# A change to a kernel

A Trainium2 kernel in raw Bass. Each change is traced through the code before it is run; then its result is given, and at the end why.

## The inputs

From the reference program:

~~~python
D_MODEL = 1024
BATCH = 1
SEQ = 2048
DEPTH = 1
DEC_BATCH = 8
DEC_SEQ = 8
PAST_LEN = 4096
PAGE_SIZE = 128
D_CONV = D_MODEL // 2
CONV_WIDTH = 3
N_HEADS = 8
HEAD_DIM = 64
N_KV_HEADS = 2
GROUP = N_HEADS // N_KV_HEADS
D_ATT = N_HEADS * HEAD_DIM
D_KV = N_KV_HEADS * HEAD_DIM
N_IDX_HEADS = 8
IDX_DIM = 64
TOPK_MAX = 256
Q_BLOCK = 128
EPS = 1e-6
NEG = -1e30
IN_SIZES = (D_CONV, D_CONV, D_CONV, D_CONV, D_ATT, D_KV, D_KV, D_ATT,
            N_IDX_HEADS * IDX_DIM, IDX_DIM, N_IDX_HEADS, D_MODEL, D_MODEL)
D_IN = sum(IN_SIZES)
kernel_name = "hybrid_conv_dsa_gated_decode_step"
_drawn_inputs = setup_inputs
def setup_inputs(seed: int = 0) -> dict:
    key = jax.random.key(seed)
    ks = jax.random.split(key, 16)
    n_pages = PAST_LEN // PAGE_SIZE
    used = DEC_BATCH * n_pages
    n_phys = used + max(1, used // 4)
    f = jnp.float32
    x_prompt = jax.random.normal(ks[0], (BATCH, SEQ, D_MODEL), f)
    x_sample = jax.random.normal(ks[1], (DEC_BATCH, DEC_SEQ, D_MODEL), f)
    cache_k = jax.random.normal(ks[2], (DEPTH, n_phys, PAGE_SIZE, N_KV_HEADS, HEAD_DIM), f)
    cache_v = jax.random.normal(ks[3], (DEPTH, n_phys, PAGE_SIZE, N_KV_HEADS, HEAD_DIM), f)
    cache_kidx = jax.random.normal(ks[4], (DEPTH, n_phys, PAGE_SIZE, IDX_DIM), f)
    state_conv = jax.random.normal(ks[5], (DEPTH, DEC_BATCH, CONV_WIDTH - 1, D_CONV), f)
    page_table = jax.random.permutation(ks[6], n_phys)[:used].reshape(DEC_BATCH, n_pages).astype(jnp.int32)
    norm_gain = 1.0 + 0.1 * jax.random.normal(ks[7], (DEPTH, D_MODEL), f)
    w_in = jax.random.normal(ks[8], (DEPTH, D_MODEL, D_IN), f) * D_MODEL ** -0.5
    conv_w = jax.random.normal(ks[9], (DEPTH, CONV_WIDTH, D_CONV), f) * CONV_WIDTH ** -0.5
    w_up_conv = jax.random.normal(ks[10], (DEPTH, D_CONV, D_MODEL), f) * D_CONV ** -0.5
    w_up_attn = jax.random.normal(ks[11], (DEPTH, D_ATT, D_MODEL), f) * D_ATT ** -0.5
    w_out = jax.random.normal(ks[12], (DEPTH, D_MODEL, D_MODEL), f) * D_MODEL ** -0.5
    final_gain = 1.0 + 0.1 * jax.random.normal(ks[13], (D_MODEL,), f)
    return {"x_prompt": x_prompt, "x_sample": x_sample, "cache_k": cache_k, "cache_v": cache_v,
            "cache_kidx": cache_kidx, "state_conv": state_conv, "page_table": page_table,
            "norm_gain": norm_gain, "w_in": w_in, "conv_w": conv_w, "w_up_conv": w_up_conv,
            "w_up_attn": w_up_attn, "w_out": w_out, "final_gain": final_gain}
def setup_inputs(seed=0):
    import zlib
    import numpy as np
    out = dict(_drawn_inputs(seed))
    spreads = {}
    factors = {}
    for name, (base, spread) in spreads.items():
        noise = np.random.default_rng([zlib.crc32(name.encode()), seed]).standard_normal(out[name].shape)
        drawn = base * np.exp(spread * noise) if base else spread * noise
        out[name] = __import__('jax').numpy.asarray(drawn.astype(out[name].dtype))
    for name, factor in factors.items():
        out[name] = (out[name] * factor).astype(out[name].dtype)
    return out
~~~

## The kernel

This version passes the check below. Parts that the changes do not touch are left out, as marked.

~~~python
from contextlib import ExitStack, contextmanager
import concourse.bass as bass
from concourse import mybir
F32 = mybir.dt.float32
I32 = mybir.dt.int32
ALU = mybir.AluOpType
ACT = mybir.ActivationFunctionType
AX_X = mybir.AxisListType.X
D = 1024
S = 2048
DB, DT = 8, 8
ST = DB * DT
DC = 512
NH, HD, NKV = 8, 64, 2
G = NH // NKV
NI, ID = 8, 64
PAGE, NPAGE = 128, 32
PAST = PAGE * NPAGE
TOPK = 256
EPS = 1e-6
P = 128
KC = D // P
NT = S // P
BAND = 512
NBAND = S // BAND
TPB = BAND // P
# ... lines 27 to 30 left out
ISCALE = float(NI) ** -0.5
# ... lines 32 to 34 left out
KVW = 2 * NKV * HD
IKW = ID + NI
class Named:
    pass
class Chain:
    def __init__(self, eng, sem):
        self.eng, self.sem, self.n = eng, sem, 0
    def done(self, ins):
        ins.then_inc(self.sem, 1)
        self.n += 1
        self.eng.wait_ge(self.sem, self.n)
class Stage:
    def __init__(self, nc, ctx, name):
        self.nc, self.ctx, self.name, self.sems = nc, ctx, name, []
    def sb(self, name, shape, dt=F32):
        return self.ctx.enter_context(self.nc.sbuf_tensor(f"{self.name}_{name}", shape, dt))
    def psum(self, name, shape):
        return self.ctx.enter_context(self.nc.psum_tensor(f"{self.name}_{name}", shape, F32))
    def sem(self, name):
        self.sems.append(self.ctx.enter_context(self.nc.semaphore(f"{self.name}_{name}")))
        return self.sems[-1]
# ... lines 56 to 62 left out
def refined_rstd(nc, v, ms, tmp, rstd, std):
    v.done(nc.vector.reciprocal(rstd, std))
    v.done(nc.vector.tensor_tensor(tmp, rstd, rstd, ALU.mult))
    v.done(nc.vector.tensor_tensor(tmp, tmp, ms, ALU.mult))
    v.done(nc.vector.tensor_scalar(tmp, tmp, -0.5, 1.5, ALU.mult, ALU.add))
    v.done(nc.vector.tensor_tensor(rstd, rstd, tmp, ALU.mult))
def stage_constants(nc, c):
    with ExitStack() as ctx:
        m = Stage(nc, ctx, "const")
        iotas, cleared, made = m.sem("iotas"), m.sem("cleared"), m.sem("made")
        keys = m.sb("keys", [P, S], I32)
        with m.round() as block:
            @block.gpsimd
            def _(pool):
                nc.gpsimd.memset(c.ident[:], 0.0).then_inc(cleared, 1)
                nc.gpsimd.iota(keys[:], [[1, S]], base=0, channel_multiplier=-1).then_inc(iotas, 1)
                pool.wait_ge(cleared, 1)
                nc.gpsimd.affine_select(out=c.ident[:], in_=c.ident[:], compare_op=ALU.not_equal, fill=1.0,
                                        base=0, pattern=[[-1, P]], channel_multiplier=1).then_inc(made, 1)
            @block.vector
            def _(dve):
                dve.wait_ge(iotas, 1)
                nc.vector.tensor_copy(c.keypos[:], keys[:]).then_inc(made, 1)
# ... lines 86 to 110 stand in the diff
        k_out = a["new_k_prompt"].rearrange("l b (t p) h d -> (l b t) p (h d)", p=P)
        v_out = a["new_v_prompt"].rearrange("l b (t p) h d -> (l b t) p (h d)", p=P)
        i_out = a["new_kidx_prompt"].rearrange("l b (t p) d -> (l b t) p d", p=P)
        with m.round() as block:
            @block.sync
            def _(sp):
                sp.dma_start(gain[:], a["norm_gain"][0:1, :].to_broadcast([P, D])).then_inc(weights, 16)
                sp.dma_start(wkv[:], win[:, :, O_K:O_K + KVW]).then_inc(weights, 16)
# ... lines 119 to 132 stand in the diff
                        sp.wait_ge(evacuated, t + 1)
                        _, ko, vo, io = dram(t)
# ... lines 135 to 242 stand in the diff
                    a["new_kidx_sample"].rearrange("l b t d -> (l b t) d"))
        tiles(1, ST, sample_dram, lambda t: (c.xsT[:], c.ksT[:], c.iksT[:], c.vs[:], c.iws[:]))
# ... lines 245 to 252 stand in the diff
        m = Stage(nc, ctx, "attn")
        qT = m.sb("qT", [P, 2, 2, 4, BAND])
        q_idx = m.sb("q_idx", [P, NI, P])
        q_att = m.sb("q_att", [P, NH, P])
        work = m.sb("work", [P, 2 * S])
        acc = work[:, 0:S]
        relu = work[:, S:2 * S].rearrange("p (n k) -> p n k", k=512)
        bias_h = relu
        prob = m.sb("prob", [P, 2, S])
        bias = m.sb("bias", [P, S])
        w_q = [x.rearrange("p (k n) -> p k n", k=KC) for x in (work[:], prob[:].rearrange("p s k -> p (s k)"))]
        probT = m.sb("probT", [P, 2, 4, P])
        later = m.sb("later", [P, P])
        att = m.sb("att", [P, NH * HD])
        attT = m.sb("attT", [P, 4, P])
        w_rest = m.sb("w_rest", [P, 2, KC, P])
        rest = m.sb("rest", [P, 3, 512])
        best = m.sb("best", [P, 8])
# ... lines 271 to 274 left out
        ps_s = m.psum("ps_s", [P, 4, 512])
        ps_p = m.psum("ps_p", [P, 2, 4, P])
        ps_o = m.psum("ps_o", [P, NH * HD])
        ps_r = m.psum("ps_r", [P, 512])
        (loaded, projected, kept, q_staged, next_staged, scored, rectified, summed, scaled,
         multiplied, biased, maxed, exped, turned, turned_kept, weighted, normalised, att_turned,
         att_kept, stored, rest_done, rest_kept, own) = [m.sem(n) for n in (
            "loaded", "projected", "kept", "q_staged", "next_staged", "scored", "rectified", "summed",
            "scaled", "multiplied", "biased", "maxed", "exped", "turned", "turned_kept",
            "weighted", "normalised", "att_turned", "att_kept", "stored", "rest_done", "rest_kept", "own")]
        w_in = [m.sem(f"w_in{s}") for s in range(2)]
        rest_stored = [m.sem(f"rest_stored{s}") for s in range(3)]
# ... lines 287 to 290 left out
        def project():
            with m.round() as block:
                @block.sync
                def _(sp):
                    for j, col in enumerate((O_IQ, O_Q)):
                        sp.dma_start(w_q[j], win[:, :, col:col + NH * HD]).then_inc(w_in[j], 16)
                    sp.wait_ge(kept, 1)
                    for g in (R_C, R_U):
                        sp.dma_start(rest_out[g].rearrange("n p t -> p n t")[:, :, 0:LEAD],
                                     zeros[:].rearrange("p (n t) -> p n t", t=LEAD)
                                     ).then_inc(stored, 16)
                    sp.wait_ge(stored, 32)
                    for j in range(2):
                        sp.wait_ge(w_in[j], 16)
                @block.tensor
                def _(pe):
                    for g in range(8):
                        if g % 4 == 0:
                            pe.wait_ge(w_in[g // 4], 16)
                        if g >= 4:
                            pe.wait_ge(projected, g - 3)
                        for k in range(KC):
                            last = nc.tensor.matmul(ps_s[:, g % 4, :], w_q[g // 4][:, k, (g % 4) * P:(g % 4 + 1) * P],
                                                    c.xnT[:, k, 0:BAND], start=(k == 0), stop=(k == KC - 1))
                        last.then_inc(loaded, 1)
                @block.scalar
                def _(act):
                    for g in range(8):
                        act.wait_ge(loaded, g + 1)
                        nc.scalar.activation(qT[:, 0, g // 4, g % 4, :], ps_s[:, g % 4, :], ACT.Copy,
                                             scale=1.0 if g < 4 else QSCALE).then_inc(projected, 1)
                @block.vector
                def _(dve):
                    v = Chain(dve, own)
                    nc.vector.memset(zeros[:], 0.0).then_inc(kept, 1)
                    nc.vector.memset(q_idx[:], 0.0)
                    nc.vector.memset(q_att[:], 0.0)
                    v.done(nc.vector.tensor_scalar(later[:], c.keypos[:, 0:P], 0.0, MASKED, ALU.is_gt, ALU.mult))
        def key_chunks(tokens):
            return [(k, min(512, tokens - k)) for k in range(0, tokens, 512)]
        def tile(T):
            b, i = divmod(T, TPB)
            fresh = T < NT
# ... lines 334 to 339 left out
            ahead = [O_IQ + i * P, O_Q + i * P] if b + 1 < NBAND else []
            done = sum(REST_LOADS[:T])
            quarters = [divmod(q, 4) for q in range(done, done + REST_LOADS[T])]
            loads = ahead + [GROUPS[g] + n * P for g, n in quarters]
# ... lines 344 to 350 left out
            with m.round() as block:
                @block.sync
                def _(sp):
                    def load(j):
                        sp.dma_start(w_rest[:, j % 2], win[:, :, loads[j]:loads[j] + P]
                                     ).then_inc(w_in[j % 2], 16)
                    for j in range(min(2, len(loads))):
                        load(j)
# ... lines 359 to 374 left out
                def _(act):
# ... lines 376 to 389 left out
                    def keep_rest(n):
                        for step in slot(n):
# ... lines 392 to 397 left out
                            if r is None:
                                nc.scalar.activation(qT[:, (b + 1) % 2, j, i, :], ps_r[:], ACT.Copy, scale=QSCALE if j else 1.0).then_inc(rest_kept, 1)
# ... lines 400 to 409 left out
                    for h in range(NH):
# ... lines 411 to 416 left out
                        for ch in range(before):
                            j = h * before + ch
                            act.wait_ge(turned, j + 1)
# ... lines 420 to 428 left out
                    if fresh:
                        if before:
                            act.wait_ge(multiplied, N)
                        for hh in range(2):
                            for kv in range(NKV):
                                nc.scalar.activation(q_att[kv * 64:kv * 64 + 64, kv * G + hh:kv * G + G:2, :],
                                                     qT[hh * 64:hh * 64 + 64, b % 2, 1, 2 * kv:2 * kv + 2,
                                                        i * P:(i + 1) * P], ACT.Copy).then_inc(next_staged, 1)
                    if T + 1 < NT:
                        nb, ni = divmod(T + 1, TPB)
                        act.wait_ge(rest_kept, len(items))
                        for hh in range(2):
                            half = slice(hh * 64, hh * 64 + 64)
                            nc.scalar.activation(q_idx[half, hh::2, :], qT[half, nb % 2, 0, :, ni * P:(ni + 1) * P],
                                                 ACT.Copy).then_inc(q_staged, 1)
                    if before:
                        act.wait_ge(att_turned, 1)
                        nc.scalar.activation(attT[:], ps_p[:, 0], ACT.Copy).then_inc(att_kept, 1)
                @block.vector
                def _(dve):
# ... lines 449 to 466 left out
                    def bias_head(h):
                        if h >= 2:
                            dve.wait_ge(turned, (h - 1) * before)
# ... lines 470 to 479 left out
                        nc.vector.tensor_scalar(negmax[:, h:h + 1], negmax[:, h:h + 1], -1.0, None,
                                                ALU.mult).then_inc(maxed, 1)
# ... lines 482 to 500 left out
                    if before:
# ... lines 502 to 504 left out
                        nc.vector.tensor_tensor(att[:].rearrange("p (h d) -> p h d", d=HD),
                                                ps_o[:].rearrange("p (h d) -> p h d", d=HD),
                                                rowsum[:].unsqueeze(2).to_broadcast([P, NH, HD]),
                                                ALU.mult).then_inc(normalised, 1)
                @block.tensor
                def _(pe):
# ... lines 511 to 537 left out
                    def transpose(h, ch):
                        j = h * before + ch
                        if j >= 2:
                            pe.wait_ge(turned_kept, j - 1)
                        for u in range(att_keys[ch][1] // P):
                            last = nc.tensor.transpose(ps_p[:, j % 2, u, :],
                                                       prob[:, h % 2, ch * 512 + u * P:ch * 512 + (u + 1) * P],
                                                       c.ident[:])
                        last.then_inc(turned, 1)
                    def weigh(h, ch):
                        j = h * before + ch
                        kv = h // G
                        pe.wait_ge(turned_kept, j + 1)
                        for u in range(att_keys[ch][1] // P):
                            t = ch * 4 + u
                            last = nc.tensor.matmul(ps_o[:, h * HD:(h + 1) * HD], probT[:, j % 2, u, :],
                                                    c.v[:, t * P + kv * HD:t * P + (kv + 1) * HD],
                                                    start=(t == 0), stop=(t == T - 1))
                        last.then_inc(weighted, 1)
# ... lines 557 to 575 left out
                    if before:
                        pe.wait_ge(normalised, 1)
                        pe.wait_ge(turned_kept, N)
                        for n in range(4):
                            last = nc.tensor.transpose(ps_p[:, 0, n, :], att[:, n * P:(n + 1) * P], c.ident[:])
                        last.then_inc(att_turned, 1)
# ... lines 582 to 584 left out
KEYS = PAST + ST
# ... lines 586 to 591 left out
        k.rows = m.sb("rows", [P, DB], I32)
# ... lines 593 to 610 left out
def sample_scores(nc, c, a, o):
    (rows, table, ints, step8, low, same_t, same_b, later, newpos, slopes) = (
        o.rows, o.table, o.ints, o.step8, o.low, o.same_t, o.same_b, o.later, o.newpos, o.slopes)
    sel, spread, iq_bd, q_bd, iw_rows, bias = o.sel, o.spread, o.iq_bd, o.q_bd, o.iw_rows, o.bias
    with ExitStack() as ctx:
        m = Stage(nc, ctx, "sidx")
        kidx = m.sb("kidx", [P, DB, TPR * ID])
        with ExitStack() as inner:
# ... lines 619 to 622 left out
            (tabled, loaded, stored, spread_in, ready, rowed, gathered, projected, kept, own) = [w.sem(n) for n in (
                "tabled", "loaded", "stored", "spread_in", "ready", "rowed", "gathered", "projected", "kept", "own")]
            win = a["w_in"].rearrange("l (k p) n -> (l p) k n", p=P)
            with w.round() as block:
# ... lines 627 to 664 left out
                def _(pe):
                    pe.wait_ge(loaded, 32)
                    for g in range(8):
                        for k in range(KC):
                            last = nc.tensor.matmul(ps[:, g, :], wq[:, g // 4, k, (g % 4) * P:(g % 4 + 1) * P],
                                                    c.xsT[:, k, :], start=(k == 0), stop=(k == KC - 1))
                    last.then_inc(projected, 1)
                @block.scalar
                def _(act):
                    act.wait_ge(projected, 1)
                    nc.scalar.activation(qs[:, 0], ps[:, 0:4, :], ACT.Copy)
                    nc.scalar.activation(qs[:, 1], ps[:, 4:8, :], ACT.Copy, scale=QSCALE).then_inc(kept, 1)
                @block.vector
                def _(dve):
# ... lines 679 to 693 left out
                    for h in range(NH):
                        v.done(nc.vector.tensor_scalar(slopes[:, h, :], same_t[0:ST, :], SLOPES[h], None, ALU.mult))
                    for b in range(DB):
                        v.done(nc.vector.tensor_scalar(spread[:, b, :], slopes[:].rearrange("p h t -> p (h t)"),
                                                       same_b[0:ST, b:b + 1], None, ALU.mult))
# ... lines 699 to 701 left out
                    dve.wait_ge(kept, 1)
                    for par in range(2):
                        for hh in range(2):
                            dst = iq_bd[par * 64:par * 64 + 64, :, par * 64:par * 64 + 64]
                            v.done(nc.vector.tensor_copy(
                                dst.rearrange("d b (n i t) -> d i n b t", i=2, t=DT)[:, hh],
                                qs[hh * 64:hh * 64 + 64, 0].rearrange("d n (b t) -> d n b t", t=DT)))
                    for kv in range(NKV):
                        for hh in range(2):
                            dst = q_bd[kv * 64:kv * 64 + 64, :, kv * 32:kv * 32 + 32]
                            v.done(nc.vector.tensor_copy(
                                dst.rearrange("d b (n i t) -> d i n b t", i=2, t=DT)[:, hh],
                                qs[hh * 64:hh * 64 + 64, 1, 2 * kv:2 * kv + 2].rearrange("d n (b t) -> d n b t", t=DT)))
# ... lines 715 to 719 left out
        ps_t = m.psum("ps_t", [P, 2, 4, P])
        ps_i = m.psum("ps_i", [P, 2, 512])
        ps_s = m.psum("ps_s", [ST, 2, 2, 512])
        (turned, kept, scored, rectified, summed, read, positioned, own, rest_done, rest_kept) = [m.sem(n) for n in (
            "turned", "kept", "scored", "rectified", "summed", "read", "positioned", "own", "rest_done", "rest_kept")]
        w_loaded = [m.sem(f"w_loaded{s}") for s in range(2)]
        rest_stored = [m.sem(f"rest_stored{s}") for s in range(4)]
# ... lines 727 to 731 left out
        with m.round() as block:
            @block.tensor
            def _(pe):
                def turn(g):
                    ch, b = items[g]
                    if g >= 2:
                        pe.wait_ge(kept, g - 1)
                    for u in range(4):
                        t = (ch * 4 + u) * 2
                        last = nc.tensor.transpose(ps_t[:, g % 2, u, :], kidx[:, b, t * ID:(t + 2) * ID], c.ident[:])
                    last.then_inc(turned, 1)
                def score_of(g):
# ... lines 744 to 746 left out
                    if ch < 4:
                        pe.wait_ge(kept, g + 1)
# ... lines 749 to 753 left out
                def sum_heads(g):
# ... lines 755 to 758 left out
                    if ch < 4:
                        for par in range(2):
                            half = slice(par * 64, par * 64 + 64)
                            last = nc.tensor.matmul(ps_s[:, ch % 2, par, :], sel[half, b, :], relu[half, g % 2, :],
                                                    start=(b == 0), stop=(b == DB - 1))
                    else:
                        last = nc.tensor.matmul(ps_s[:, 0, 0, 0:ST], sel[0:64, b, :], relu[0:64, g % 2, 0:ST],
                                                start=(b == 0), stop=(b == DB - 1))
                    last.then_inc(summed, 1)
                turn(0)
                for g in range(len(items)):
                    if g + 1 < 4 * DB:
                        turn(g + 1)
# ... lines 772 to 776 left out
            def _(act):
                for g in range(4 * DB):
                    act.wait_ge(turned, g + 1)
                    if g >= 2:
                        act.wait_ge(scored, g - 1)
                    nc.scalar.activation(keysT[:, g % 2, :], ps_t[:, g % 2].rearrange("p u k -> p (u k)"),
                                         ACT.Copy).then_inc(kept, 1)
            @block.vector
            def _(dve):
                v = Chain(dve, own)
                def rectify(g):
# ... lines 788 to 790 left out
                    if g >= 2:
                        dve.wait_ge(summed, g - 1)
                    nc.vector.tensor_scalar(relu[0:n, g % 2, 0:width], ps_i[0:n, g % 2, 0:width], 0.0,
                                            iw_rows[0:n, b:b + 1], ALU.max, ALU.mult).then_inc(rectified, 1)
                def collect(ch):
                    dve.wait_ge(summed, (ch + 1) * DB)
                    if ch == 4:
                        v.done(nc.vector.tensor_tensor(score[:, PAST:KEYS], ps_s[:, 0, 0, 0:ST], later[:], ALU.add))
                        return
                    by_key = score[:, 0:PAST].rearrange("r (p v q) -> r q v p", v=TPR // 2, q=2)
                    for par in range(2):
                        last = nc.vector.tensor_copy(by_key[:, par, ch * 4:ch * 4 + 4, :],
                                                     ps_s[:, ch % 2, par, :].rearrange("r (v p) -> r v p", p=P))
                    last.then_inc(read, 1)
                for g in range(len(items)):
                    rectify(g)
                    if g >= DB and g % DB == 1:
# ... lines 808 to 814 stand in the diff
            def _(pool):
                nc.gpsimd.iota(kpos[:], [[1, PAST]], base=-PAST, channel_multiplier=0).then_inc(positioned, 1)
            @block.sync
            def _(sp):
                def load(j):
                    g, n = loads[j]
                    sp.dma_start(w_rest[:, j % 2], win[:, :, GROUPS[g] + n * P:GROUPS[g] + (n + 1) * P]
                                 ).then_inc(w_loaded[j % 2], 16)
                load(0)
                load(1)
                for i, (j, ch) in enumerate(steps):
                    (g, n), (t0, width) = loads[j], CHUNKS[ch]
                    sp.wait_ge(rest_kept, i + 1)
                    sp.dma_start(rest_out[g][n][:, LEAD + t0:LEAD + t0 + width], rest[:, i % 4, 0:width]
                                 ).then_inc(rest_stored[i % 4], 16)
                    if ch == len(CHUNKS) - 1 and j + 2 < len(loads):
                        load(j + 2)
# ... lines 832 to 834 left out
            def _(pe):
                for i, (j, ch) in enumerate(steps):
# ... lines 837 to 840 left out
                    for k in range(KC):
                        x = c.xnT[:, k, ch * 512:(ch + 1) * 512] if ch < NBAND else c.xsT[:, k, :]
                        last = nc.tensor.matmul(ps_i[:, i % 2, 0:CHUNKS[ch][1]], w_rest[:, j % 2, k, :], x,
                                                start=(k == 0), stop=(k == KC - 1))
                    last.then_inc(rest_done, 1)
            @block.scalar
            def _(act):
                for i, (j, ch) in enumerate(steps):
# ... lines 849 to 852 left out
                    nc.scalar.activation(rest[:, i % 4, 0:width], ps_i[:, i % 2, 0:width], ACT.Copy
                                         ).then_inc(rest_kept, 1)
            @block.vector
            def _(dve):
# ... lines 857 to 860 left out
                v.done(nc.vector.tensor_scalar(bias[:], score[:], TAKEN, -BIG, ALU.not_equal, ALU.mult))
# ... lines 862 to 866 left out
                v.done(nc.vector.scalar_tensor_tensor(bias[:, PAST:KEYS], later[:], BIG / -MASKED,
                                                      bias[:, PAST:KEYS], ALU.mult, ALU.add))
def sample_attend(nc, c, a, o):
    rows, spread, q_bd, bias, attT = o.rows, o.spread, o.q_bd, o.bias, o.attT
    with ExitStack() as ctx:
        m = Stage(nc, ctx, "satt")
        R = NH * DT
# ... lines 874 to 885 left out
        ps_t = m.psum("ps_t", [P, 2, 4, P])
        ps_s = m.psum("ps_s", [R, 2, 512])
        ps_p = m.psum("ps_p", [P, 2, 8, R])
        ps_o = m.psum("ps_o", [R, P])
        ps_f = m.psum("ps_f", [HD, R])
        (indexed, staged, turned, kept, multiplied, moved, maxed, exped, p_turned, p_kept, weighted,
         normalised, att_turned, att_kept, stored, own) = [m.sem(n) for n in (
            "indexed", "staged", "turned", "kept", "multiplied", "moved", "maxed", "exped", "p_turned", "p_kept",
            "weighted", "normalised", "att_turned", "att_kept", "stored", "own")]
        k_in = [m.sem(f"k_in{u}") for u in range(2)]
        v_in = [m.sem(f"v_in{u}") for u in range(2)]
# ... lines 897 to 899 left out
        def pair(i):
            with m.round() as block:
                @block.gpsimd
                def _(pool):
                    pool.wait_ge(indexed, 1)
                    for dst, src, sems in ((keys, k_src, k_in), (values, v_src, v_in)):
                        for u in range(2):
                            pool.indirect_dma_start(dst[:, u].rearrange("p v d -> p (v d)"), None, src,
# ... lines 908 to 914 left out
                def _(pe):
                    pe.wait_ge(staged, 2)
                    def turn(u, ch):
                        g = u * NC + ch
                        if ch == 0:
                            pe.wait_ge(k_in[u], 16)
                        if g >= 2:
                            pe.wait_ge(kept, g - 1)
                        for n in range(4):
                            last = nc.tensor.transpose(ps_t[:, g % 2, n, :], keys[:, u, ch * 4 + n, :], c.ident[:])
                        last.then_inc(turned, 1)
                    def scores(u, ch):
# ... lines 927 to 929 left out
                        if ch < NC:
                            pe.wait_ge(kept, u * NC + ch + 1)
# ... lines 932 to 938 left out
                    def p_turn(u, q):
# ... lines 940 to 942 left out
                        if q < 4:
                            for n in range(8):
                                v = q * 8 + n
                                last = nc.tensor.transpose(ps_p[:, g % 2, n, :], prob[:, u, v * P:(v + 1) * P],
                                                           c.ident[0:R, 0:R])
                        else:
                            last = nc.tensor.transpose(ps_p[0:ST, g % 2, 0, :], prob[:, u, PAST:KEYS], c.ident[0:R, 0:R])
                        last.then_inc(p_turned, 1)
                    def weigh(u, q):
# ... lines 952 to 957 left out
                        if q < 4:
                            for n in range(8):
                                v = q * 8 + n
                                last = nc.tensor.matmul(ps_o[:], probT[:, g % 2, n, :], values[:, u, v, :],
                                                        start=(v == 0), stop=False)
                        else:
                            last = nc.tensor.matmul(ps_o[:], probT[0:ST, g % 2, 0, :], c.vs[:], start=False, stop=True)
                        last.then_inc(weighted, 1)
# ... lines 966 to 972 left out
                    for u in range(2):
# ... lines 974 to 982 left out
                        nc.tensor.transpose(ps_f[:], att[:, u, :], c.ident[0:R, 0:R]).then_inc(att_turned, 1)
                @block.scalar
                def _(act):
                    nc.scalar.activation(q_st[:], q_bd[:, bass.ds(i * 2, 2), :], ACT.Copy).then_inc(staged, 1)
                    nc.scalar.activation(spread_st[:], spread[:, bass.ds(i * 2, 2), :], ACT.Copy).then_inc(staged, 1)
# ... lines 988 to 991 left out
                    for u in range(2):
                        for ch in range(NC):
                            g = u * NC + ch
                            act.wait_ge(turned, g + 1)
                            if g >= 2:
                                act.wait_ge(multiplied, (g - 2) // NC * (NC + 1) + (g - 2) % NC + 1)
                            nc.scalar.activation(keysT[:, g % 2, :], ps_t[:, g % 2].rearrange("p u k -> p (u k)"),
                                                 ACT.Copy).then_inc(kept, 1)
                    exp(0)
                    exp(1)
                    for u in range(2):
                        for q in range(5):
# ... lines 1004 to 1007 left out
                            if q < 4:
                                nc.scalar.activation(probT[:, g % 2], ps_p[:, g % 2], ACT.Copy).then_inc(p_kept, 1)
                            else:
                                nc.scalar.activation(probT[0:ST, g % 2, 0, :], ps_p[0:ST, g % 2, 0, :],
                                                     ACT.Copy).then_inc(p_kept, 1)
                        act.wait_ge(att_turned, u + 1)
                        dst = attT[:].rearrange("d h (b t) -> d h b t", t=DT)[:, :, bass.ds(i * 2 + u, 1), :]
                        nc.scalar.activation(dst, ps_f[:].rearrange("d (h t) -> d h t", t=DT).unsqueeze(2),
                                             ACT.Copy).then_inc(att_kept, 1)
                    act.wait_ge(att_kept, 2)
                @block.vector
                def _(dve):
                    v = Chain(dve, own)
                    nc.vector.tensor_copy(row_ids[:], rows[:, bass.ds(i * 2, 2)]).then_inc(indexed, 1)
                    for u in range(2):
# ... lines 1023 to 1031 left out
                        nc.vector.tensor_scalar(negmax[:, u:u + 1], negmax[:, u:u + 1], -1.0, None,
                                                ALU.mult).then_inc(maxed, 1)
                    for u in range(2):
# ... lines 1035 to 1037 left out
                        for kv in range(NKV):
                            r = slice(kv * 32, kv * 32 + 32)
                            last = nc.vector.tensor_scalar(att[r, u, :], ps_o[r, kv * HD:(kv + 1) * HD],
                                                           rowsum[r, u:u + 1], None, ALU.mult)
                        last.then_inc(normalised, 1)
# ... lines 1043 to 1049 left out
def stage_merge(nc, a):
    with ExitStack() as ctx:
# ... lines 1052 to 1070 left out
        st = m.sb("st", [P, 2, 8])
        ps_u = m.psum("ps_u", [P, 4, 512])
        ps_y = m.psum("ps_y", [P, 2, D])
        (weights, next_in, az_acted, z_acted, ga_acted, gc_acted, gated, convolved, outs, x_in, upped, taken,
         merged_n, out_done, added, squared, meaned, rooted, finished, own, own_act) = [m.sem(n) for n in (
            "weights", "next_in", "az_acted", "z_acted", "ga_acted", "gc_acted", "gated", "convolved", "outs", "x_in",
            "upped", "taken", "merged_n", "out_done", "added", "squared", "meaned", "rooted", "finished", "own", "own_act")]
        stored = [m.sem(f"stored{s}") for s in range(2)]
        both = gates[:].rearrange("p (h n) t -> p h n t", h=2)
# ... lines 1080 to 1105 left out
        with m.round() as block:
            @block.sync
            def _(sp):
# ... lines 1109 to 1111 left out
                sp.dma_start(gain[:], a["final_gain"].rearrange("(a d) -> a d", a=1).to_broadcast([P, D])).then_inc(weights, 16)
# ... lines 1113 to 1128 left out
        def band(width, x_src, y_dst, following, sample=False, last=False):
            rows = min(width, P)
            nt = width // rows
            with m.round() as block:
                @block.sync
                def _(sp):
                    sp.dma_start(x[0:rows, 0:nt, :], x_src).then_inc(x_in, 16)
# ... lines 1136 to 1197 left out
                def _(dve):
# ... lines 1199 to 1214 left out
                    nc.vector.tensor_tensor(attn[:, :, 0:width], attn[:, :, 0:width], silu[:, :, 0:width],
                                            ALU.mult).then_inc(gated, 1)
                    for n in range(KC):
# ... lines 1218 to 1227 left out
                        elif n == 5:
                            dve.wait_ge(z_acted, 1)
                            nc.vector.tensor_tensor(conv[:, :, 0:width], conv[:, :, 0:width], y_conv,
                                                    ALU.mult).then_inc(convolved, 1)
                        dve.wait_ge(upped, n + 1)
                        dve.wait_ge(ga_acted, n // 2 + 1)
                        nc.vector.tensor_tensor(merged[:, n, 0:width], ps_u[:, n % 4, 0:width],
                                                gates[:, KC + n, 0:width], ALU.mult).then_inc(taken, 1)
                    for n in range(KC):
# ... lines 1237 to 1240 left out
                        nc.vector.tensor_tensor(part[:, 0:width], ps_u[:, n % 4, 0:width],
                                                gates[:, n, 0:width], ALU.mult).then_inc(taken, 1)
# ... lines 1243 to 1245 left out
                    dve.wait_ge(x_in, 16)
# ... lines 1247 to 1252 left out
                    def finish(t):
# ... lines 1254 to 1257 left out
                        nc.vector.tensor_copy(st[0:rows, s, 6:7], st[0:rows, s, 1:2]).then_inc(meaned, 1)
                        dve.wait_ge(rooted, t + 1)
                        refined_rstd(nc, v, st[0:rows, s, 1:2], st[0:rows, s, 4:5], st[0:rows, s, 3:4],
                                     st[0:rows, s, 2:3])
                        nc.vector.scalar_tensor_tensor(y[0:rows, s, :], y[0:rows, s, :], st[0:rows, s, 3:4],
                                                       gain[0:rows, :], ALU.mult, ALU.mult).then_inc(finished, 1)
# ... lines 1264 to 1267 left out
                def _(act):
# ... lines 1269 to 1275 left out
                    for t in range(nt):
# ... lines 1277 to 1280 left out
                        nc.scalar.activation(st[0:rows, s, 5:6], st[0:rows, s, 0:1], ACT.Copy).then_inc(squared, 1)
                        act.wait_ge(meaned, t + 1)
                        nc.scalar.activation(st[0:rows, s, 2:3], st[0:rows, s, 1:2], ACT.Sqrt).then_inc(rooted, 1)
# ... lines 1284 to 1292 left out
        def sb(name, shape):
            return ctx.enter_context(nc.sbuf_tensor(name, shape, F32))
        c = Named()
        c.ident = sb("ident", [P, P])
# ... lines 1297 to 1324 left out
def kernel(**inputs):
# ... lines 1326 to 1329 left out
    dram, arrays = {}, {}
    for name in INPUTS:
        x = np.ascontiguousarray(inputs[name])
        arrays[f"in_{name}"] = x
        dram[name] = nc.dram_tensor(f"in_{name}", x.shape, mybir.dt.from_np(x.dtype), kind="ExternalInput").ap()
    for name, shape in OUTPUTS.items():
        dram[name] = nc.dram_tensor(f"out_{name}", shape, F32, kind="ExternalOutput").ap()
    dram["attn_t"] = nc.dram_tensor("attn_t", (NH * HD, S + ST), F32).ap()
    dram["rest_t"] = nc.dram_tensor("rest_t", (len(GROUPS) * 512, LEAD + S + ST), F32).ap()
    dram["iw_scratch"] = nc.dram_tensor("iw_scratch", (DB, NI, DT), F32).ap()
# ... lines 1340 to 1342 left out
~~~

## The check

Each version is built for the chip and then run in the instruction-level simulator with its race detector on. The run must end, and the outputs must be finite and agree with the reference within bounds. A version can fail by a data race, a semaphore race, a deadlock, NaN or inf, wrong values, a read of memory that it has not written, or a refusal by the build. The simulator fills memory that was never written with NaN and refuses most reads of bytes that still belong to an earlier tile. The race detector takes semaphore waits and drains, with what follows from them, as order. Queue order serves between TensorE's matmuls and transposes, except in the row-tile case below; on another engine it does not order a compute instruction's write after an earlier compute instruction's read, whatever the distance. It also counts as data races, when nothing orders them, two engines on one PSUM bank and 32-partition quadrant, reads included; two matmuls from different row tiles of one tiling mode into one bank and quadrant; and two Pool instructions in which different Q7 cores both read or both write the same 16 partitions, the cores being counted from each operand's start partition. A wait on an engine's compute instruction covers its earlier compute instructions. Most reads of SBUF or PSUM bytes last written under another tensor's name are refused, padding included.

## Change 1, to the kernel above

~~~diff
--- before.py
+++ after.py
@@ -86,25 +86,27 @@
 def stage_norm(nc, c, a):
     with ExitStack() as ctx:
         m = Stage(nc, ctx, "norm")
+        XBUF = 4
+        TPR_NORM = 8
         gain = m.sb("gain", [P, D])
         wkv = m.sb("wkv", [P, KC, KVW])
         wik = m.sb("wik", [P, KC, IKW])
-        x_in = m.sb("x_in", [P, 2, D])
+        x_in = m.sb("x_in", [P, XBUF, D])
         xn = m.sb("xn", [P, 2, D])
         junk = m.sb("junk", [P, D])
         xt = m.sb("xt", [P, 2, KC, P])
         kv = m.sb("kv", [P, 2, KVW])
         ik = m.sb("ik", [P, 2, 2, ID])
-        st = m.sb("st", [P, 2, 8])
-        ps_t = m.psum("ps_t", [P, KC, P])
-        ps_kv = m.psum("ps_kv", [P, 512])
-        ps_kt = m.psum("ps_kt", [P, 4, P])
+        st = m.sb("st", [P, XBUF, 8])
+        ps_t = m.psum("ps_t", [P, 2, KC, P])
+        ps_kv = m.psum("ps_kv", [P, 2, 512])
+        ps_kt = m.psum("ps_kt", [P, 2, 4, P])
         (weights, squared, meaned, rooted, normed, turned, staged, kept, projected, evacuated,
          k_turned, k_kept, own) = [m.sem(n) for n in (
             "weights", "squared", "meaned", "rooted", "normed", "turned", "staged", "kept",
             "projected", "evacuated", "k_turned", "k_kept", "own")]
         own_act = m.sem("own_act")
-        x_ready = [m.sem(f"x_ready{s}") for s in range(2)]
+        x_ready = [m.sem(f"x_ready{s}") for s in range(XBUF)]
         stored = [m.sem(f"stored{s}") for s in range(2)]
         x_tiles = a["x_prompt"].rearrange("b (t p) d -> (b t) p d", p=P)
         win = a["w_in"].rearrange("l (k p) n -> (l p) k n", p=P)
@@ -119,14 +121,16 @@
                 sp.dma_start(wik[:], win[:, :, O_IK:O_IK + IKW]).then_inc(weights, 16)
                 sp.wait_ge(weights, 48)
         def tiles(n, rows, dram, dst):
+            def at(k):
+                return 0 <= k < n
             with m.round() as block:
                 @block.sync
                 def _(sp):
                     def load(t):
-                        if t >= 2:
-                            sp.wait_ge(normed, t - 1)
-                        sp.dma_start(x_in[0:rows, t % 2, :], dram(t)[0]).then_inc(x_ready[t % 2], 16)
-                    for t in range(min(n, 2)):
+                        if t >= XBUF:
+                            sp.wait_ge(normed, t - XBUF + 1)
+                        sp.dma_start(x_in[0:rows, t % XBUF, :], dram(t)[0]).then_inc(x_ready[t % XBUF], 16)
+                    for t in range(min(n, XBUF)):
                         load(t)
                     for t in range(n):
                         s = t % 2
@@ -135,108 +139,132 @@
                         sp.dma_start(ko, kv[0:rows, s, 0:P]).then_inc(stored[s], 16)
                         sp.dma_start(vo, kv[0:rows, s, P:2 * P]).then_inc(stored[s], 16)
                         sp.dma_start(io, ik[0:rows, s, 0, :]).then_inc(stored[s], 16)
-                        if t + 2 < n:
-                            load(t + 2)
+                        if t + XBUF < n:
+                            load(t + XBUF)
                     for s in range(min(n, 2)):
                         sp.wait_ge(stored[s], 48 * ((n + 1 - s) // 2))
                 @block.scalar
                 def _(act):
                     o = Chain(act, own_act)
-                    def root(t):
-                        s = t % 2
-                        act.wait_ge(x_ready[s], 16 * (t // 2 + 1))
-                        if t >= 2:
-                            act.wait_ge(normed, t - 1)
+                    def square(t):
+                        s = t % XBUF
+                        act.wait_ge(x_ready[s], 16 * (t // XBUF + 1))
+                        if t >= XBUF:
+                            act.wait_ge(normed, t - XBUF + 1)
                         o.done(nc.scalar.activation(junk[0:rows, :], x_in[0:rows, s, :], ACT.Square,
                                                     accum_out=st[0:rows, s, 0:1]))
                         nc.scalar.activation(st[0:rows, s, 5:6], st[0:rows, s, 0:1], ACT.Copy).then_inc(squared, 1)
+                    def root(t):
                         act.wait_ge(meaned, t + 1)
-                        nc.scalar.activation(st[0:rows, s, 2:3], st[0:rows, s, 1:2], ACT.Sqrt).then_inc(rooted, 1)
+                        nc.scalar.activation(st[0:rows, t % XBUF, 2:3], st[0:rows, t % XBUF, 1:2], ACT.Sqrt
+                                             ).then_inc(rooted, 1)
                     def keep(t):
-                        xd, kd, ikd, _, _ = dst(t)
                         act.wait_ge(staged, t + 1)
-                        nc.scalar.activation(xd, ps_t[:, :, 0:rows], ACT.Copy).then_inc(kept, 1)
+                        nc.scalar.activation(dst(t)[0], ps_t[:, t % 2, :, 0:rows], ACT.Copy).then_inc(kept, 1)
+                    def keep_keys(t):
+                        _, kd, ikd, _, _ = dst(t)
                         act.wait_ge(k_turned, t + 1)
-                        nc.scalar.activation(kd, ps_kt[:, 0, 0:rows], ACT.Copy)
-                        nc.scalar.activation(ikd, ps_kt[:, 1, 0:rows], ACT.Copy).then_inc(k_kept, 1)
-                    for t in range(n + 1):
-                        if t < n:
-                            root(t)
-                        if t >= 1:
-                            keep(t - 1)
+                        nc.scalar.activation(kd, ps_kt[:, t % 2, 0, 0:rows], ACT.Copy)
+                        nc.scalar.activation(ikd, ps_kt[:, t % 2, 1, 0:rows], ACT.Copy).then_inc(k_kept, 1)
+                    for k in range(n + 4):
+                        if at(k):
+                            square(k)
+                        if at(k - 1):
+                            root(k - 1)
+                        if at(k - 2):
+                            keep(k - 2)
+                        if at(k - 4):
+                            keep_keys(k - 4)
                 @block.vector
                 def _(dve):
                     v = Chain(dve, own)
-                    def norm(t):
-                        s = t % 2
+                    def mean(t):
+                        s = t % XBUF
                         dve.wait_ge(squared, t + 1)
-                        if t >= 2:
-                            dve.wait_ge(turned, t - 1)
                         v.done(nc.vector.tensor_scalar(st[0:rows, s, 1:2], st[0:rows, s, 5:6], 1.0 / D, EPS,
                                                        ALU.mult, ALU.add))
                         nc.vector.tensor_copy(st[0:rows, s, 6:7], st[0:rows, s, 1:2]).then_inc(meaned, 1)
+                    def norm(t):
+                        s = t % XBUF
                         dve.wait_ge(rooted, t + 1)
                         refined_rstd(nc, v, st[0:rows, s, 1:2], st[0:rows, s, 4:5], st[0:rows, s, 3:4],
                                      st[0:rows, s, 2:3])
-                        nc.vector.scalar_tensor_tensor(xn[0:rows, s, :], x_in[0:rows, s, :], st[0:rows, s, 3:4],
+                        if t >= 2:
+                            dve.wait_ge(turned, t - 1)
+                        nc.vector.scalar_tensor_tensor(xn[0:rows, t % 2, :], x_in[0:rows, s, :], st[0:rows, s, 3:4],
                                                        gain[0:rows, :], ALU.mult, ALU.mult).then_inc(normed, 1)
+                    def stage(t):
+                        dve.wait_ge(turned, t + 1)
+                        if t >= 2:
+                            dve.wait_ge(projected, t - 1)
+                        nc.vector.tensor_copy(xt[:, t % 2, :, 0:rows], ps_t[:, t % 2, :, 0:rows]).then_inc(staged, 1)
                     def evacuate(t):
                         s = t % 2
                         _, _, _, vd, iwd = dst(t)
-                        dve.wait_ge(turned, t + 1)
-                        if t >= 2:
-                            dve.wait_ge(projected, t - 1)
-                        nc.vector.tensor_copy(xt[:, s, :, 0:rows], ps_t[:, :, 0:rows]).then_inc(staged, 1)
                         dve.wait_ge(projected, t + 1)
                         if t >= 2:
                             dve.wait_ge(stored[s], 48 * (t // 2))
                             dve.wait_ge(k_turned, t - 1)
-                        nc.vector.tensor_copy(kv[0:rows, s, :], ps_kv[0:rows, 0:KVW])
-                        nc.vector.tensor_copy(vd, ps_kv[0:rows, P:2 * P])
-                        nc.vector.tensor_scalar(iwd, ps_kv[0:rows, KVW + ID:KVW + IKW], ISCALE, None, ALU.mult)
-                        nc.vector.tensor_copy(ik[0:rows, s, 0, :], ps_kv[0:rows, KVW:KVW + ID])
-                        nc.vector.tensor_copy(ik[0:rows, s, 1, :], ps_kv[0:rows, KVW:KVW + ID]).then_inc(evacuated, 1)
-                    for t in range(n + 1):
-                        if t < n:
-                            norm(t)
-                        if t >= 1:
-                            evacuate(t - 1)
+                        nc.vector.tensor_copy(kv[0:rows, s, :], ps_kv[0:rows, s, 0:KVW])
+                        nc.vector.tensor_copy(vd, ps_kv[0:rows, s, P:2 * P])
+                        nc.vector.tensor_scalar(iwd, ps_kv[0:rows, s, KVW + ID:KVW + IKW], ISCALE, None, ALU.mult)
+                        nc.vector.tensor_copy(ik[0:rows, s, 0, :], ps_kv[0:rows, s, KVW:KVW + ID])
+                        nc.vector.tensor_copy(ik[0:rows, s, 1, :], ps_kv[0:rows, s, KVW:KVW + ID]).then_inc(evacuated, 1)
+                    for k in range(n + 3):
+                        if at(k):
+                            mean(k)
+                        if at(k - 1):
+                            norm(k - 1)
+                        if at(k - 2):
+                            stage(k - 2)
+                        if at(k - 3):
+                            evacuate(k - 3)
                 @block.tensor
                 def _(pe):
-                    for t in range(n):
-                        s = t % 2
+                    def turn(t):
                         pe.wait_ge(normed, t + 1)
-                        if t >= 1:
-                            pe.wait_ge(kept, t)
+                        if t >= 2:
+                            pe.wait_ge(kept, t - 1)
                         for k in range(KC):
-                            last = nc.tensor.transpose(ps_t[:, k, 0:rows], xn[0:rows, s, k * P:(k + 1) * P],
+                            last = nc.tensor.transpose(ps_t[:, t % 2, k, 0:rows], xn[0:rows, t % 2, k * P:(k + 1) * P],
                                                        c.ident[0:rows, 0:rows])
                         last.then_inc(turned, 1)
+                    def project(t):
+                        s = t % 2
                         pe.wait_ge(staged, t + 1)
-                        if t >= 1:
-                            pe.wait_ge(evacuated, t)
+                        if t >= 2:
+                            pe.wait_ge(evacuated, t - 1)
                         for k in range(KC):
-                            nc.tensor.matmul(ps_kv[0:rows, 0:KVW], xt[:, s, k, 0:rows], wkv[:, k, :],
+                            nc.tensor.matmul(ps_kv[0:rows, s, 0:KVW], xt[:, s, k, 0:rows], wkv[:, k, :],
                                              start=(k == 0), stop=(k == KC - 1))
                         for k in range(KC):
-                            last = nc.tensor.matmul(ps_kv[0:rows, KVW:KVW + IKW], xt[:, s, k, 0:rows],
+                            last = nc.tensor.matmul(ps_kv[0:rows, s, KVW:KVW + IKW], xt[:, s, k, 0:rows],
                                                     wik[:, k, :], start=(k == 0), stop=(k == KC - 1))
                         last.then_inc(projected, 1)
+                    def turn_keys(t):
+                        s = t % 2
                         pe.wait_ge(evacuated, t + 1)
-                        if t >= 1:
-                            pe.wait_ge(k_kept, t)
-                        nc.tensor.transpose(ps_kt[:, 0, 0:rows], kv[0:rows, s, 0:P], c.ident[0:rows, 0:rows])
-                        nc.tensor.transpose(ps_kt[:, 1, 0:rows], ik[0:rows, s, :, :].rearrange("p a d -> p (a d)"),
+                        if t >= 2:
+                            pe.wait_ge(k_kept, t - 1)
+                        nc.tensor.transpose(ps_kt[:, s, 0, 0:rows], kv[0:rows, s, 0:P], c.ident[0:rows, 0:rows])
+                        nc.tensor.transpose(ps_kt[:, s, 1, 0:rows], ik[0:rows, s, :, :].rearrange("p a d -> p (a d)"),
                                             c.ident[0:rows, 0:rows]).then_inc(k_turned, 1)
-        with nc.Fori(0, NBAND) as i:
+                    for k in range(2, n + 4):
+                        if at(k - 2):
+                            turn(k - 2)
+                        if at(k - 3):
+                            project(k - 3)
+                        if at(k - 4):
+                            turn_keys(k - 4)
+        with nc.Fori(0, NT // TPR_NORM) as i:
             def dram(t):
-                u = i * TPB + t
+                u = i * TPR_NORM + t
                 return x_tiles[u], k_out[u], v_out[u], i_out[u]
             def dst(t):
-                u = i * TPB + t
+                u = i * TPR_NORM + t
                 return (c.xnT[:, :, bass.ds(u * P, P)], c.kT[:, bass.ds(u * P, P)], c.ikT[:, bass.ds(u * P, P)],
                         c.v[:, bass.ds(u * P, P)], c.iw[:, bass.ds(u * NI, NI)])
-            tiles(TPB, P, dram, dst)
+            tiles(TPR_NORM, P, dram, dst)
         def sample_dram(t):
             return (a["x_sample"].rearrange("b t d -> (b t) d"), a["new_k_sample"].rearrange("l b t h d -> (l b t) (h d)"),
                     a["new_v_sample"].rearrange("l b t h d -> (l b t) (h d)"),
@@ -245,8 +273,7 @@
 GROUPS = [O_B, O_C, O_U, O_Z, O_AZ, O_GC, O_GC + 512, O_GA, O_GA + 512]
 R_B, R_C, R_U, R_Z, R_AZ, R_GC, R_GA = 0, 1, 2, 3, 4, 5, 7
 LEAD = 2
-REST_LOADS = [0, 0, 0, 1, 1, 1, 1, 2, 2, 2, 2, 2, 3, 3, 3, 3, 2]
-BESIDE_SAMPLES = [7, 8]
+REST_LOADS = [0, 0, 0, 1, 1, 1, 1, 2, 1, 2, 2, 2, 3, 3, 3, 3, 1]
 CHUNKS = [(ch * 512, 512) for ch in range(NBAND)] + [(S, ST)]
 def stage_prompt_attention(nc, c, a):
     with ExitStack() as ctx:
@@ -808,7 +835,7 @@
                         collect(g // DB - 1)
                 collect(4)
                 dve.wait_ge(read, 4)
-        loads = [(g, n) for g in BESIDE_SAMPLES for n in range(4)]
+        loads = [divmod(q, 4) for q in range(sum(REST_LOADS), 4 * len(GROUPS))]
         steps = [(j, ch) for j in range(len(loads)) for ch in range(len(CHUNKS))]
         with m.round() as block:
             @block.gpsimd
~~~

### Trace

1. Hunks in order.
- Buffers: `x_in`, `st` and `x_ready` grow to `XBUF = 4` slots; `ps_t`, `ps_kv`, `ps_kt` gain a slot axis of 2.
- Sync: loads use `t % XBUF`, wait `normed >= t - 3`, four loads first.
- ScalarE splits into `square`, `root`, `keep`, `keep_keys`; VectorE into `mean`, `norm`, `stage`, `evacuate`; TensorE into `turn`, `project`, `turn_keys`, each skewed by `k`. The loop becomes 2 trips of 8 tiles.
- `REST_LOADS` entries 8 and 16 fall from 2 to 1; `BESIDE_SAMPLES` goes.
- `loads` in `sample_scores` is derived from `sum(REST_LOADS)`.

2. PSUM space. `ps_t` is 2×8×128×4 = 8192 bytes, 4 banks; `ps_kv` 4096, 2 banks; `ps_kt` 4096, 2 banks. The total is 16384 bytes, the 8 banks the Trainium skill page "PSUM — Partial Sum Buffer" gives, so it fits exactly. Each slot starts on a bank boundary. Matmul outputs span columns 0:256 and 256:328 (`KVW` = 256, `IKW` = 72), inside one bank.

3. SBUF in the norm stage, per partition: `gain` 4096, `wkv` 8192, `wik` 2304, `x_in` 16384, `xn` 8192, `junk` 4096, `xt` 8192, `kv` 2048, `ik` 1024, `st` 128, together 54656 bytes. The persistent allocations are left out; `c.xnT` at 8×2048×4 is 65536 and `kT`, `ikT`, `v`, `keypos` about 8192 each. Roughly 155 KiB stays far from the limit.

4. Deadlock, n = 8. Orders:
- ScalarE step k: square(k), root(k-1), keep(k-2), keep_keys(k-4).
- VectorE step k: mean(k), norm(k-1), stage(k-2), evacuate(k-3).
- TensorE step k: turn(k-2), project(k-3), turn_keys(k-4).
Does any wait point forward? mean(k) needs square(k), first in ScalarE step k. root(k-1) needs mean(k-1), step k-1. norm(k-1) needs root(k-1) and turn(k-3), TensorE step k-1. turn(k-2) needs norm(k-2) (step k-1) and `kept >= k-3`, keep(k-4), step k-2. stage(k-2) needs turn(k-2), first in TensorE step k. project(k-3) needs stage(k-3), step k-1, and evacuate(k-5). evacuate(k-3) needs project(k-3) of step k, which depends only on earlier steps, and turn_keys(k-5), step k-1. turn_keys(k-4) needs evacuate(k-4), step k-1, and keep_keys(k-6). keep(k-2) follows stage(k-2), which needs nothing from ScalarE beyond root(k-1). No cycle among these three.

5. Sync in that chain. square(4) needs load(4), issued after `sp.wait_ge(evacuated, 1)` and `normed >= 1`. evacuate(0) lies in VectorE step 3, after mean(3), which needs square(3), fed by an initial load. In general load(t+4) needs evacuate(t) in step t+3, and square(t+4) is step t+4. evacuate(t) waits `stored[s] >= 48*(t//2)`: for t = 2, the stores of tile 0, issued after evacuate(0). For t = 7, 144 on `stored[1]` from tiles 1, 3, 5. The tail waits 192 on both. All are reachable.

6. Loop ends. ScalarE k runs to 11, keep_keys(7) included. VectorE to 10, evacuate(7). TensorE 2 to 11, turn_keys(7). For n = 1: every function runs once for t = 0, and the tail waits `stored[0] >= 48`. Every tile is covered; u = i×8 + t runs 0 to 15.

7. `x_in` and `x_ready`. load(t) overwrites slot t%4 after `normed >= t-3`, norm(t-4), which followed root(t-4) and so square(t-4). square(5) waits `x_ready[1] >= 32`; only loads 1 and 5 feed it, and load 5 is issued after norm(1), which followed the wait for 16. One DMA is in flight per semaphore, as the Trainium skill page "DMA: Bandwidth & Descriptors" asks.

8. `st` slot t%4. Columns 0 and 5 are written by square(t) after `normed >= t-3`; the reader mean(t-4) precedes norm(t-4), and a wait covers earlier instructions. Column 0 to its copy is ordered by `o.done`; that copy for tile t-4 led to mean and norm. Column 1 is rewritten by mean(t): its readers root(t-4), the copy to column 6 and `refined_rstd` all precede norm(t-4), and `squared >= t+1` carries the `normed` wait. Column 3, read by the final instruction of norm(t-4), is covered by that same chain before norm(t). Column 2 is written by root(t) after mean(t). `junk` rewrites are chained by `o.done`. Closed.

9. `xn` slot t%2. norm(t) waits `turned >= t-1`, turn(t-2), now directly before the write. `refined_rstd` does not touch `xn`, so moving the wait costs nothing.

10. `ps_t` slot t%2. Can two engines meet on a bank? turn(t) waits `kept >= t-1`; keep(t-2) waited on stage(t-2), so both readers are done. stage(t) waits `turned >= t+1`; keep(t) waits `staged >= t+1`, so VectorE and ScalarE reads are serial. Meanwhile turn(t+1) and stage(t+1) use the other two banks.

11. `xt`: stage(t) waits `projected >= t-1`; project(t) waits `staged >= t+1`. `ps_kv`: project(t) waits `evacuated >= t-1`, whose last instruction covers the four copies before it; evacuate(t) waits `projected >= t+1`. The second group's `start` clears bits after the first group has finished accumulating, and data stays. No fault there.

12. `kv`, `ik`: evacuate(t) waits for the stores of tile t-2 and `k_turned >= t-1`. Can `stored[s]` be filled by a later DMA? Tile t's stores follow evacuate(t), so 48×(t//2) counts exactly the earlier ones. `ps_kt`: turn_keys(t) waits `k_kept >= t-1`; keep_keys(t) waits `k_turned >= t+1`. Each slot owns one bank.

13. Round end. The body of `round` is left out. The last ScalarE instruction still increments `k_kept` unwaited, with final counts of 8 instead of 4; every increment made within the round has a matching count in steps 4 to 6, and both store semaphores and all `x_ready` counts (32) are waited in full.

14. `REST_LOADS`. Old sum: 4 + 10 + 12 + 2 = 28, groups 0 to 6. New sum: 4 + (2+1+2+2+2) + 12 + 1 = 26. `loads` becomes `divmod(q, 4)` for q = 26 to 35: (6,2), (6,3), (7,0) to (8,3), 10 entries, 50 steps. All 36 quarters are written once. In `tile`, `done` and `quarters` derive from the list; T = 8 gets q = 6, T = 16 gets q = 25 = (6,1). Counts of 1 already occur at T = 3 to 6, and `min(2, len(loads))` bounds the first loads. T = 16 with a single load and no `ahead` is new; the lines placing those steps (344 to 350) are left out.

15. Group 6 in `sample_scores`. It is `O_GC + 512`; the evacuation there is a plain `ACT.Copy`, and in the merge stage `gc_acted` names a later activation. The matching attention lines are left out. `load(j + 2)` follows `rest_kept >= i+1` for the last chunk of j, so slot j%2 is free.

16. Weighing. No fault follows from the printed lines. The riskiest new access is turn(t) writing `ps_t` slot t%2 in a full PSUM, closed by `pe.wait_ge(kept, t - 1)` together with `act.wait_ge(staged, t + 1)`. The remaining doubt is the unseen handling of a single load at T = 16. The version is expected to pass.

Verdict before the run: it passes the check (chance of passing: 82 in 100).

### Result

The version passed the check.

## Why change 1 passed

A near version failed with a data race:

~~~text
PsumBankConflict: PSUM bank conflict (core 0): PE WRITE(norm_ps_kt) and the earlier Activation READ(norm_ps_kt) both use PSUM bank 6, partitions 0-31, and nothing orders them: the earlier instruction is Activation instruction #19 and engine PE is only synchronized with Activation instructions through #16.
Prior Instruction I-384 : ACT Activation out=[dt.float32@ikT_set:R[Activation_tmp_382][[2048, 128], [1, 128]]] in=[dt.float32@norm_ps_kt_set+128:[[512, 128], [1, 128]], 0, 1, 0] func=ActivationFunctionType.Copy  update:S[norm_k_kept]++1
[cut]
~~~

From that version to this one:

~~~diff
--- before.py
+++ after.py
@@ -101,5 +101,5 @@
         ps_t = m.psum("ps_t", [P, 2, KC, P])
         ps_kv = m.psum("ps_kv", [P, 2, 512])
-        ps_kt = m.psum("ps_kt", [P, 2, 2, P])
+        ps_kt = m.psum("ps_kt", [P, 2, 4, P])
         (weights, squared, meaned, rooted, normed, turned, staged, kept, projected, evacuated,
          k_turned, k_kept, own) = [m.sem(n) for n in (
~~~

The tightest place is `ps_kt`. The change lets `turn_keys(t)` wait only `pe.wait_ge(k_kept, t - 1)`, which covers `keep_keys(t - 2)`, so TensorE may write slot `t % 2` while ScalarE still reads the other slot for tile t - 1. The deciding rule comes from the Trainium skill page "PSUM — Partial Sum Buffer": two engines on one bank and quadrant at once collide, even at different addresses. The check counts the same as a race.

The line `ps_kt = m.psum("ps_kt", [P, 2, 4, P])` keeps it right. A slot is 4×128×4 = 2048 bytes, a whole bank, although only indices 0 and 1 are used.

The near version had `[P, 2, 2, P]`: 2×128×4 = 1024 bytes a slot, both slots in one bank. Its message shows a row of 512 elements and bank 6, which follows the 4 + 2 banks of `ps_t` and `ps_kv`. The earlier read, I-384, is the `ikd` copy at offset 128, in slot 0, incrementing `norm_k_kept`. Counting the activations in ScalarE's order, #19 is that copy in `keep_keys(0)` and #16 is `root(3)`, which TensorE reaches through `normed >= 4` in `turn(3)`. The PE write is therefore `turn_keys(1)` into slot 1, in the same TensorE step, which has no `k_kept` wait since `t >= 2` is false. By the skill page such an overlap on a chip raises an error and corrupts reads (not run).

The trace in hindsight. Step 13 is wrong in saying that every increment in the round has a matching count: the highest printed waits on `kept` and `k_kept` are 6, at t = 7, so increments 7 and 8 of both go unwaited in the printed lines. The verdict did not turn on this. Step 12 decided it, with "Each slot owns one bank" beside the `k_kept >= t-1` wait, resting on the bank count of step 2 (8192 + 4096 + 4096 = 16384 bytes). Step 16 ranked `ps_t` as the riskiest access; the near version broke at `ps_kt`, and the trace did not note that the unused indices 2 and 3 are what separate the slots. Steps 3, 13, 14 and 15 rested on left-out lines: the persistent allocations, the body of `round`, and the placing of the loads. The result settles those doubts for the simulator, the single load at T = 16 included.

To carry over. When a PSUM tensor gains a slot axis and a wait is relaxed from the previous tile to the one before it, compute the bytes per slot and check that each slot fills whole 2 KiB banks. Otherwise TensorE writing one slot and another engine reading the other meet in one bank.
